# A change to a kernel

A Trainium2 kernel in Tile for eight cores. Each change is traced through the code before it is run; then its result is given, and at the end why.

## The reference

~~~python
import math
import jax, jax.numpy as jnp
from jax import lax
import numpy as np
D_MODEL = 2048
BATCH = 1
SEQ = 256
DEPTH = 1
CHUNK = 64
Q_BLOCK = 128
MIX_WIDTH = D_MODEL
MLA_HEADS = 8
MLA_Q_RANK = 512
MLA_KV_RANK = 256
MLA_NOPE_DIM = 128
MLA_ROPE_DIM = 64
MLA_V_DIM = 128
FOX_HEADS = 8
FOX_HEAD_DIM = 128
D_FF = 5632
MACARON_WEIGHT = 0.5
ROPE_THETA = 10000.0
EPS = 1e-6
N_MOD = 9
FOX_WIDTH = FOX_HEADS * FOX_HEAD_DIM
IN_SIZES = (MLA_Q_RANK, MLA_KV_RANK, MLA_ROPE_DIM, FOX_WIDTH, FOX_WIDTH, FOX_WIDTH, FOX_HEADS)
IN_WIDTH = sum(IN_SIZES)
IN_OFFSETS = tuple(int(v) for v in np.cumsum(IN_SIZES)[:-1])
kernel_name = "hybrid_mla_fox_macaron_adaln_block"
def rmsnorm(x, g):
    xf = x.astype(jnp.float32)
    xf = xf * lax.rsqrt(jnp.mean(xf * xf, axis=-1, keepdims=True) + EPS)
    return xf.astype(x.dtype) * g
def modulate(h, shift, scale):
    return h * (1 + scale[:, None, :]) + shift[:, None, :]
def swiglu(h, w_gate, w_up, w_down):
    return (jax.nn.silu(h @ w_gate) * (h @ w_up)) @ w_down
def rotary(x, pos):
    half = x.shape[-1] // 2
    inv = ROPE_THETA ** (-jnp.arange(half, dtype=jnp.float32) / half)
    ang = pos.astype(jnp.float32)[:, None] * inv[None, :]
    cos = jnp.cos(ang)[None, :, None, :].astype(x.dtype)
    sin = jnp.sin(ang)[None, :, None, :].astype(x.dtype)
    x1, x2 = x[..., :half], x[..., half:]
    return jnp.concatenate([x1 * cos - x2 * sin, x1 * sin + x2 * cos], axis=-1)
def blocked_attention(q, k, v, scale, logit_fn):
    S = q.shape[1]
    outs = []
    for i in range(S // Q_BLOCK):
        q0 = i * Q_BLOCK
        kv_len = q0 + Q_BLOCK
        s = jnp.einsum('bqhd,bkhd->bhqk', q[:, q0:kv_len], k[:, :kv_len]).astype(jnp.float32) * scale
        p = jax.nn.softmax(logit_fn(s, q0, kv_len), axis=-1)
        outs.append(jnp.einsum('bhqk,bkhd->bqhd', p.astype(v.dtype), v[:, :kv_len]))
    return jnp.concatenate(outs, axis=1)
def chunk_causal_logits(s, q0, kv_len):
    t = q0 + jnp.arange(Q_BLOCK)
    src = jnp.arange(kv_len)
    mask = (src[None, :] // CHUNK) <= (t[:, None] // CHUNK)
    return jnp.where(mask[None, None], s, -jnp.inf)
def hybrid_mixer(h, pos, w_in, b_forget, g_q_a, w_uq, g_kv_a, w_ukv, w_o):
    B, S, _ = h.shape
    proj = h @ w_in
    q_a, kv_a, k_pe, fq, fk, fv, f_logit = jnp.split(proj, IN_OFFSETS, axis=-1)
    q = (rmsnorm(q_a, g_q_a) @ w_uq).reshape(B, S, MLA_HEADS, MLA_NOPE_DIM + MLA_ROPE_DIM)
    kv = (rmsnorm(kv_a, g_kv_a) @ w_ukv).reshape(B, S, MLA_HEADS, MLA_NOPE_DIM + MLA_V_DIM)
    k_nope, v_mla = kv[..., :MLA_NOPE_DIM], kv[..., MLA_NOPE_DIM:]
    q_mla = jnp.concatenate([q[..., :MLA_NOPE_DIM], rotary(q[..., MLA_NOPE_DIM:], pos)], axis=-1)
    k_rope = rotary(k_pe[:, :, None, :], pos)
    k_mla = jnp.concatenate(
        [k_nope, jnp.broadcast_to(k_rope, (B, S, MLA_HEADS, MLA_ROPE_DIM))], axis=-1)
    o_mla = blocked_attention(q_mla, k_mla, v_mla,
                              1.0 / math.sqrt(MLA_NOPE_DIM + MLA_ROPE_DIM), chunk_causal_logits)
    log_f = jax.nn.log_sigmoid((f_logit + b_forget).astype(jnp.float32))
    cum = jnp.cumsum(log_f, axis=1).transpose(0, 2, 1)
    def fox_logits(s, q0, kv_len):
        bias = cum[:, :, q0:kv_len, None] - cum[:, :, None, :kv_len]
        t = q0 + jnp.arange(Q_BLOCK)
        mask = jnp.arange(kv_len)[None, :] <= t[:, None]
        return jnp.where(mask[None, None], s + bias, -jnp.inf)
    o_fox = blocked_attention(fq.reshape(B, S, FOX_HEADS, FOX_HEAD_DIM),
                              fk.reshape(B, S, FOX_HEADS, FOX_HEAD_DIM),
                              fv.reshape(B, S, FOX_HEADS, FOX_HEAD_DIM),
                              1.0 / math.sqrt(FOX_HEAD_DIM), fox_logits)
    o = jnp.concatenate([o_mla.reshape(B, S, MLA_HEADS * MLA_V_DIM),
                         o_fox.reshape(B, S, FOX_WIDTH)], axis=-1)
    return o @ w_o
def setup_float32(seed: int = 0) -> dict:
    key = jax.random.key(0)
    ks = jax.random.split(key, 32)
    f32 = jnp.float32
    L, D = DEPTH, D_MODEL
    def w(k, shape, fan_in, mult=1.0):
        return jax.random.normal(k, shape, f32) * (mult * fan_in ** -0.5)
    def gain(k, dim):
        return 1.0 + 0.05 * jax.random.normal(k, (L, dim), f32)
    return {
        "x": jax.random.normal(ks[0], (BATCH, SEQ, D), f32),
        "c": jax.random.normal(ks[1], (BATCH, D), f32),
        "w_ada": w(ks[2], (L, D, N_MOD * D), D, 0.5),
        "b_ada": 0.02 * jax.random.normal(ks[3], (L, N_MOD * D), f32),
        "g_ffn1_pre": gain(ks[4], D),
        "g_ffn1_post": gain(ks[5], D),
        "w1_gate": w(ks[6], (L, D, D_FF), D),
        "w1_up": w(ks[7], (L, D, D_FF), D),
        "w1_down": w(ks[8], (L, D_FF, D), D_FF),
        "g_mix_pre": gain(ks[9], D),
        "g_mix_post": gain(ks[10], D),
        "w_in": w(ks[11], (L, D, IN_WIDTH), D),
        "b_forget": jax.random.uniform(ks[12], (L, FOX_HEADS), f32, 1.0, 4.0),
        "g_q_a": gain(ks[13], MLA_Q_RANK),
        "w_uq": w(ks[14], (L, MLA_Q_RANK, MLA_HEADS * (MLA_NOPE_DIM + MLA_ROPE_DIM)), MLA_Q_RANK),
        "g_kv_a": gain(ks[15], MLA_KV_RANK),
        "w_ukv": w(ks[16], (L, MLA_KV_RANK, MLA_HEADS * (MLA_NOPE_DIM + MLA_V_DIM)), MLA_KV_RANK),
        "w_o": w(ks[17], (L, MIX_WIDTH, D), MIX_WIDTH),
        "g_ffn2_pre": gain(ks[18], D),
        "g_ffn2_post": gain(ks[19], D),
        "w2_gate": w(ks[20], (L, D, D_FF), D),
        "w2_up": w(ks[21], (L, D, D_FF), D),
        "w2_down": w(ks[22], (L, D_FF, D), D_FF),
    }
def reference_float32(x, c, w_ada, b_ada, g_ffn1_pre, g_ffn1_post, w1_gate, w1_up, w1_down,
              g_mix_pre, g_mix_post, w_in, b_forget, g_q_a, w_uq, g_kv_a, w_ukv, w_o,
              g_ffn2_pre, g_ffn2_post, w2_gate, w2_up, w2_down):
    pos = jnp.arange(x.shape[1])
    cond = jax.nn.silu(c)
    for l in range(DEPTH):
        mod = cond @ w_ada[l] + b_ada[l]
        sh1, sc1, gt1, sh2, sc2, gt2, sh3, sc3, gt3 = jnp.split(mod, N_MOD, axis=-1)
        h = modulate(rmsnorm(x, g_ffn1_pre[l]), sh1, sc1)
        y = rmsnorm(swiglu(h, w1_gate[l], w1_up[l], w1_down[l]), g_ffn1_post[l])
        x = x + MACARON_WEIGHT * gt1[:, None, :] * y
        h = modulate(rmsnorm(x, g_mix_pre[l]), sh2, sc2)
        y = hybrid_mixer(h, pos, w_in[l], b_forget[l], g_q_a[l], w_uq[l], g_kv_a[l], w_ukv[l], w_o[l])
        x = x + gt2[:, None, :] * rmsnorm(y, g_mix_post[l])
        h = modulate(rmsnorm(x, g_ffn2_pre[l]), sh3, sc3)
        y = rmsnorm(swiglu(h, w2_gate[l], w2_up[l], w2_down[l]), g_ffn2_post[l])
        x = x + MACARON_WEIGHT * gt3[:, None, :] * y
    return x
_drawn_inputs = setup_float32
def setup_float32(seed=0):
    import zlib
    import numpy as np
    out = dict(_drawn_inputs(seed))
    spreads = {}
    factors = {'g_ffn1_pre': 5.306,
     'g_ffn1_post': 6.992,
     'g_mix_pre': 3.447,
     'g_mix_post': 3.882,
     'g_q_a': 8.0,
     'g_kv_a': 6.447,
     'g_ffn2_pre': 5.647,
     'g_ffn2_post': 8.0}
    for name, (base, spread) in spreads.items():
        noise = np.random.default_rng([zlib.crc32(name.encode()), seed]).standard_normal(out[name].shape)
        drawn = base * np.exp(spread * noise) if base else spread * noise
        out[name] = __import__('jax').numpy.asarray(drawn.astype(out[name].dtype))
    for name, factor in factors.items():
        out[name] = (out[name] * factor).astype(out[name].dtype)
    return out
def setup_inputs():
    return {k: jnp.asarray(v).astype(jnp.bfloat16) for k, v in setup_float32(0).items()}
def reference(**inputs):
    out = reference_float32(**{k: v.astype(jnp.float32) for k, v in inputs.items()})
    return jax.tree.map(lambda v: v.astype(jnp.bfloat16), out)
~~~

## The kernel

This version passes the check below. Parts that the changes do not touch are left out, as marked.

~~~python
import math
import numpy as np
import ml_dtypes
import concourse.bass as bass
from concourse import mybir
F32 = mybir.dt.float32
BF = mybir.dt.bfloat16
FH = mybir.dt.float16
AF = mybir.ActivationFunctionType
OP = mybir.AluOpType
AX = mybir.AxisListType
P = 128
D = 2048
KD = 16
NF = 6
EPS = 1e-6
AHEAD = 2.35
NEG = -1e30
def input_shard_spec():
    a = ("core_a", "core_b", "hbm")
    spec = {}
    for n in ("w1_gate", "w1_up", "w2_gate", "w2_up"):
        spec[n] = (None, None, a)
    for n in ("w1_down", "w2_down"):
        spec[n] = (None, a, None)
    return spec
# ... lines 27 to 44 left out
def _sel():
    e = np.zeros((104, P))
    for i in range(64):
        e[40 + i, i] = 1.0
        e[40 + (i + 32) % 64, 64 + i] = 1.0
    return e.astype(np.float16)
def kernel(tc, ins, outs):
    nc = tc.nc
    out = outs[0]
    G = [list(range(8))]
# ... lines 55 to 58 left out
    with contextlib.ExitStack() as st:
# ... lines 60 to 62 left out
        w1p = st.enter_context(tc.sbuf_pool(name="w1p", bufs=1))
        pg = st.enter_context(tc.psum_pool(name="pg", bufs=3))
        py = st.enter_context(tc.psum_pool(name="py", bufs=2))
        ps = st.enter_context(tc.psum_pool(name="ps", bufs=3))
        def T(shape, dt, name):
            return sb.tile(shape, dt, name=name, tag=name)
        def W(shape, dt, name):
            return wk.tile(shape, dt, name=name, tag=name)
        def V(shape, dt, name):
            return w1p.tile(shape, dt, name=name, tag=name)
        nc.scalar.preload_act_table_set("natural_log_exp_and_others")
        epst = T([P, 1], F32, "epst")
        nc.vector.memset(epst[:], EPS)
        def rsqrt(o, i, scale):
            nc.scalar.activation(o, i, AF.Ln, bias=epst[:], scale=scale)
            nc.scalar.activation(o, o, AF.Exp, scale=-0.5)
        def silu_mul(o, g, u, n):
            e = W([P, P], F32, "sg")
            nc.scalar.activation(e[0:n, :], g, AF.Exp, scale=-1.0)
            nc.scalar.activation(e[0:n, :], e[0:n, :], AF.Ln, bias=1.0)
            nc.scalar.activation(e[0:n, :], e[0:n, :], AF.Exp, scale=-1.0)
            nc.vector.tensor_mul(e[0:n, :], e[0:n, :], g)
            nc.vector.tensor_mul(o, e[0:n, :], u)
        st.enter_context(tc.manual_schedule(engines={mybir.EngineType.PE, mybir.EngineType.SP, mybir.EngineType.DVE, mybir.EngineType.Activation, mybir.EngineType.Pool}))
        yrecv = [[T([P, 8, 256], FH, f"yrecv{i}{a}") for a in range(2)] for i in range(2)]
        hall = [[T([P, 8, 256], FH, f"hall{i}{a}") for a in range(2)] for i in range(2)]
        vsets = [[0, 1], [2, 4], [3], [5], [7, 6], [8]]
        modall = [T([P, 8, len(v) * 2], F32, f"modall{i}") for i, v in enumerate(vsets)]
        latall = [T([104, 8, P], FH, f"latall{a}") for a in range(2)]
        wf = T([P, 8, 16], BF, "wf")
        shared = [t[:] for l in (*yrecv, *hall) for t in l] + [t[:] for t in (*modall[:5], *latall, wf)]
        nsem = 5 + 8 + 4 + 2 + 1
        ccst = st.enter_context(contextlib.ExitStack())
        cc = ccst.enter_context(tc.collective(replica_groups=G, shared_outs=shared, sems=nsem))
        semi = iter(cc.sems)
        def gather(dst, src, pattern):
            s = next(semi)
            i = cc.remote_dma_broadcast_einops(dst, src, remote_sem=s, repeat=pattern)
            cc.wait_inc(s, i, acquire=[dst])
# ... lines 102 to 104 left out
        def load(dst, src):
# ... lines 106 to 109 left out
            for j, t in reversed(heavy):
                if acc >= AHEAD:
                    tc.add_manual_dep(i.ins, j.ins.name,
# ... lines 113 to 115 left out
            for gi in gates:
                tc.add_manual_dep(i.ins, gi.name, mybir.DependencyInfo(mybir.DependencyClass.Sync, mybir.DependencyReason.DATA), reason="gate")
            gates.clear()
            heavy.append((i, us))
            if tiny and len(heavy) > 16:
                tiny.pop(0)()
# ... lines 122 to 124 left out
        ident = cb[:, 0:P]
        identh_t = T([P, P], FH, "identh")
        nc.vector.tensor_copy(out=identh_t[:], in_=ident)
        identh = identh_t[:]
# ... lines 129 to 132 left out
        onesb = onesb_t[:]
        o256 = T([P, P], BF, "o256")
        nc.vector.memset(o256[:], 1.0 / 256)
        o512 = T([P, P], BF, "o512")
        nc.vector.memset(o512[:], 1.0 / 512)
        onesf_t = T([P, P], F32, "onesf")
        nc.vector.memset(onesf_t[:], 1.0)
# ... lines 140 to 147 left out
        x_tok = [wk.tile([P, D], BF, name="xtok", tag="big4") for a in range(2)]
# ... lines 149 to 154 left out
        def load_ada(j):
            tt = []
            for h in range(2):
                t = wad.tile([P, 8, 256], BF, name="wada", tag="wada")
                tt.append(t)
                for e in range(2):
                    r0 = h * 1024 + e * 512
                    src = ins["w_ada"][0, r0:r0 + 512, bass.ds(pid * 256 + j * D, 256)]
                    load(t[:, e * 4:(e + 1) * 4, :], src.rearrange("(k p) c -> p k c", p=P))
            return tt
# ... lines 165 to 169 left out
        nc.gpsimd.memset(wd[64:128, 2, :], 0.0)
        hT = [T([P, 6, P], FH, f"hT{a}") for a in range(2)]
        for a in range(2):
            nc.gpsimd.memset(hT[a][64:128, 2, :], 0.0)
        def load_gu(pre, nm, c0, n, t, off, kp):
            src = ins[f"{pre}_{nm}"][0, :, c0:c0 + n].rearrange("(k p) c -> p k c", p=P)
            for k in range(0, KD, kp):
                load(t[:, k:k + kp, off:off + n], src[:, k:k + kp, :])
        def load_d(pre, g):
            c = slice(g * 512, (g + 1) * 512)
            src = ins[f"{pre}_down"]
            load(wd[:, 0:2, c], src[0, 0:256, c].rearrange("(f p) c -> p f c", p=P))
            load(wd[0:64, 2, c], src[0, 256:320, c])
            load(wd[:, 3:5, c], src[0, 320:576, c].rearrange("(f p) c -> p f c", p=P))
            load(wd[:, 5, c], src[0, 576:704, c])
        def load_ffn(pre, ada=()):
            for pt in (("gate", 0, 320, wA, 0, 4), ("up", 0, 256, wB, 0, 4), ("up", 256, 448, wA, 320, 2), ("gate", 320, 384, wB, 256, 2)):
                load_gu(pre, *pt)
            for g in range(4):
                load_d(pre, g)
            for j in ada:
                wa[j] = load_ada(j)
# ... lines 192 to 197 left out
        cf = T([P, 2 * P], F32, "cf")
        sel = T([104, P], FH, "sel")
        sel_d = nc.inline_tensor(_sel(), name="seld")
        wfv = ins["w_in"][0, bass.ds(pid * 256, 256), 3904:3912].rearrange("(k p) c -> p k c", p=P)
        for d_, s_ in ((wfo[:], wfv), (bf_[0:1, 0:1], ins["b_forget"][0:1, bass.ds(pid, 1)]),
                       (glr[0:4, :], gq[0, 0:416].rearrange("(s p) -> s p", p=104)), (glr[4:5, 0:96], gq[0:1, 416:512]),
                       (glr[4:5, 96:104], gkv[0:1, 0:8]), (glr[5:7, :], gkv[0, 8:216].rearrange("(s p) -> s p", p=104)),
                       (glr[7:8, 0:40], gkv[0:1, 216:256]), (cf[:], cf_d[:, :]), (sel[:], sel_d[:, :])):
            tiny.append(lambda d_=d_, s_=s_: nc.sync.dma_start(out=d_, in_=s_))
        pT_ps = ps.tile([P, 112], BF, name="pT_ps", tag="ps")
        nc.tensor.transpose(pT_ps[:, 0:16], par[0:16, :], ident[0:16, 0:16])
        cond = T([P, 16], FH, "cond")
        ce = T([P, 16], F32, "ce")
        nc.scalar.activation(ce[:], pT_ps[:, 0:16], AF.Exp, scale=-1.0)
        nc.vector.tensor_scalar(out=ce[:], in0=ce[:], scalar1=1.0, scalar2=None, op0=OP.add)
        nc.vector.reciprocal(out=ce[:], in_=ce[:])
        nc.vector.tensor_mul(cond[:], ce[:], pT_ps[:, 0:16])
        pT2 = ps.tile([P, 112], BF, name="pT2", tag="ps")
# ... lines 216 to 219 left out
        def load_bias():
            bT = ps.tile([P, 2, 10], BF, name="bT", tag="ps")
            for c in range(2):
                nc.tensor.transpose(bT[:, c, 0:9], bown[:, c, :], ident[0:9, 0:9])
            nc.vector.tensor_copy(out=badaT[:].rearrange("p j c -> p c j"), in_=bT[:, :, 0:9])
        rope2 = cf[:, :]
        modown = {}
        def modvec(j):
            i = [i for i, v in enumerate(vsets) if j in v][0]
            if i not in modown:
                modown[i] = W([P, 2 * len(vsets[i])], F32, f"modown{i}")
            n = vsets[i].index(j)
            pm = ps.tile([P, 2], F32, name="pm", tag="ps")
            for c in range(2):
                for k in range(KD):
                    nc.tensor.matmul(pm[:, c:c + 1], lhsT=wa[j][k // 8][:, k % 8, c * P:(c + 1) * P],
                                     rhs=cond[:, k:k + 1], start=(k == 0), stop=(k == KD - 1))
            if j == 0:
                load_bias()
            nc.vector.tensor_add(modown[i][:, 2 * n:2 * n + 2], pm[:], badaT[:, j, :])
        def modsend(i):
            gather(modall[i][:], modown[i][:], "R p f -> S p R f")
        def mods(i):
            for j in vsets[i]:
                modvec(j)
            modsend(i)
        def mvec(j):
            for i, vs in enumerate(vsets):
                if j in vs:
                    n = vs.index(j)
                    return modall[i][:, :, 2 * n:2 * n + 2]
        def gain(i):
            return gains[:, i, :].rearrange("p (r c) -> p r c", c=2)
        def make_B(j_sc, gi, name):
            t = T([P, 8, 2], F32, name)
            nc.vector.scalar_tensor_tensor(out=t[:], in0=mvec(j_sc), scalar=1.0, in1=gain(gi), op0=OP.add, op1=OP.mult)
            return t[:].rearrange("p r c -> p (r c)")
        def make_A(j, gi, wgt, name):
            t = T([P, 8, 2], F32, name)
            nc.vector.scalar_tensor_tensor(out=t[:], in0=mvec(j), scalar=float(wgt), in1=gain(gi), op0=OP.mult, op1=OP.mult)
            return t[:].rearrange("p r c -> p (r c)")
        def make_S(j, name):
            t = T([P, 8, 2], F32, name)
            nc.vector.tensor_copy(out=t[:], in_=mvec(j))
            return t[:].rearrange("p r c -> p (r c)")
        xnT = [T([P, KD, P], FH, f"xnT{a}") for a in range(2)]
        h1 = xnT
        dgs = []
        for a in range(2):
            ss = W([P, 1], F32, "ss")
            junk = xnT[a][:].rearrange("p k t -> p (k t)").bitcast(BF)
            nc.scalar.activation(junk, x_tok[a][:], AF.Square, accum_out=ss[:])
            rs = W([P, 1], F32, "rs")
            rsqrt(rs[:], ss[:], 1.0 / D)
            dg = W([P, P], FH, "dg")
            nc.vector.tensor_scalar(out=dg[:], in0=ident, scalar1=rs[:], scalar2=None, op0=OP.mult)
            dgs.append(dg)
        def xprep(a, g):
            tp = py.tile([P, 4, P], F32, name="tp", tag="yp")
            for kk in range(4):
                k = g * 4 + kk
                nc.tensor.matmul(tp[:, kk, :], lhsT=x_tok[a][:, k * P:(k + 1) * P], rhs=dgs[a][:], start=True, stop=True)
            if g % 2 == 0:
                nc.scalar.copy(out=xnT[a][:, g * 4:(g + 1) * 4, :], in_=tp[:])
            else:
                nc.vector.tensor_copy(out=xnT[a][:, g * 4:(g + 1) * 4, :], in_=tp[:])
        xT = [T([P, KD, 16], F32, f"xT{a}") for a in range(2)]
        xx = [T([P, 16], F32, f"xx{a}") for a in range(2)]
        def own_x():
            tpo = ps.tile([P, KD, 32], BF, name="tpo", tag="ps")
            for k in range(KD):
                nc.tensor.transpose(tpo[:, k, :], xo[:, k * P:(k + 1) * P], ident[0:32, 0:32])
            for a in range(2):
                nc.vector.tensor_copy(out=xT[a][:], in_=tpo[:, :, a * 16:(a + 1) * 16])
        def colsums(sq, n):
            pst = ps.tile([P, n, 16], F32, name="pst", tag="ps")
            for k in range(KD):
                nc.tensor.matmul(pst[:], lhsT=onesb, rhs=sq[:, :, k, :], start=(k == 0), stop=(k == KD - 1))
            return pst
        def own_xx():
            for a in range(2):
                sq = w1p.tile([P, 1, KD, 16], BF, name="xsq", tag="s3")
                nc.scalar.activation(sq[:, 0, :, :], xT[a][:], AF.Square)
                pst = colsums(sq[:], 1)
                nc.vector.tensor_copy(out=xx[a][:], in_=pst[:, 0, :])
        def warm(n):
            t = py.tile([P, 4, P], F32, name="warm", tag="yp")
            for _ in range(n):
                nc.tensor.matmul(t[:].rearrange("p a b -> p (a b)"), lhsT=ident, rhs=x_tok[0][:, 0:512], start=True, stop=True)
        for g in range(4):
            xprep(0, g)
# ... lines 311 to 321 left out
        for a in range(2):
            for k in range(KD):
                if k % 4 == 2:
                    nc.scalar.activation(h1[a][:, k, :], xnT[a][:, k, :], AF.Identity, bias=S1[:, k:k + 1], scale=B1[:, k:k + 1])
                else:
                    (nc.gpsimd if k % 4 == 3 else nc.vector).tensor_scalar(
                        out=h1[a][:, k, :], in0=xnT[a][:, k, :], scalar1=B1[:, k:k + 1], scalar2=S1[:, k:k + 1], op0=OP.mult, op1=OP.add)
        def gate_up(f, hk, a):
            t = pg.tile([P, 2, P], F32, name="gu", tag="gu")
            gu_mm(f, hk, t, 0)
            gu_mm(f, hk, t, 1)
            gu_act(f, a, t)
        def gate_up_split(f, hk, a):
            t = pg.tile([P, 2, P], F32, name="gu", tag="gu")
            gu_mm(f, hk, t, 0)
            def rest():
                gu_mm(f, hk, t, 1)
                gu_act(f, a, t)
            return rest
        def gate_up2(hkf):
            tt = [pg.tile([P, 4, P], F32, name="gu2", tag="gu") for _ in range(2)]
            for a in range(2):
                for f in range(2):
                    gu_mm(f, hkf(a), tt[f][:, 2 * a:2 * a + 2, :], 0)
            for f in range(2):
                for a in range(2):
                    gu_mm(f, hkf(a), tt[f][:, 2 * a:2 * a + 2, :], 1)
                for a in range(2):
                    gu_act(f, a, tt[f][:, 2 * a:2 * a + 2, :])
        def gu_mm(f, hk, t, w):
            def mm(u, lf):
                for k in range(KD):
                    nc.tensor.matmul(t[:, u, :], lhsT=lf(k), rhs=hk(k), start=(k == 0), stop=(k == KD - 1))
            if f < 2:
                if w == 0:
                    mm(0, lambda k: wA[:, k, f * P:(f + 1) * P])
                else:
                    mm(1, lambda k: wB[:, k, f * P:(f + 1) * P])
            elif f == 2:
                if w == 0:
                    mm(0, lambda k: wA[:, k, 256:384])
            elif w == 0:
                mm(1, lambda k: wA[:, k, f * P:(f + 1) * P])
            else:
                mm(0, lambda k: wB[:, k, (f - 1) * P:f * P])
        def gu_act(f, a, t):
            if f == 2:
                silu_mul(hT[a][0:64, f, :], t[0:64, 0, :], t[64:128, 0, :], 64)
            else:
                silu_mul(hT[a][:, f, :], t[:, 0, :], t[:, 1, :], P)
        def proj_out(i, a, terms, fill=None, evac=None, step=2):
            ysend = wk.tile([P, 8, KD, 16], FH, name="ysend", tag="big4")
            for g in range(4):
                t = py.tile([P, 4, P], F32, name="yp", tag="yp")
# ... lines 376 to 380 left out
                dst = ysend[:, :, g * 4:(g + 1) * 4, :].rearrange("p s k t -> p k s t")
                (evac or (nc.scalar.copy if g % 2 == 0 else nc.vector.tensor_copy))(out=dst, in_=src)
                if g % step == step - 1:
                    k0, k1 = (g + 1 - step) * 4, (g + 1) * 4
                    s = next(semi)
                    o = yrecv[i][a][:, :, k0 * 16:k1 * 16]
                    inc = cc.remote_dma_broadcast_einops(o, ysend[:, :, k0:k1, :].rearrange("p s k t -> p s (k t)"),
                                                         remote_sem=s, rearrange="R p S f -> S p R f")
                    cc.wait_inc(s, inc, acquire=[o])
# ... lines 390 to 392 left out
        def go(g, n=1):
            for _ in range(n):
                next(g, None)
        def reduce_dve(yr):
            y = w1p.tile([P, KD, 16], F32, name="ysum", tag="xb")
            nc.vector.tensor_reduce(out=y[:].rearrange("p k t -> p (k t)"), in_=yr[:].rearrange("p r f -> p f r"),
                                    axis=AX.X, op=OP.add)
            return y
        def reduce(yr):
            yp = ps.tile([P, KD, 16], F32, name="ysum", tag="ps")
            for h in range(2):
                for r in range(8):
                    nc.tensor.matmul(yp[:, h * 8:(h + 1) * 8, :].rearrange("p k t -> p (k t)"), lhsT=identh,
                                     rhs=yr[:, r, h * 128:(h + 1) * 128], start=(r == 0), stop=(r == 7))
            return yp
        def bk(v):
            return v.unsqueeze(2).to_broadcast([P, KD, 16])
        def bt(v):
            return v.unsqueeze(1).to_broadcast([P, KD, 16])
        def exchange(yr, a, A, B, S, i):
            x, x2 = xT[a], xx[a]
            B = B() if callable(B) else B
            xb = V([P, KD, 16], F32, "xb")
            AB = W([P, KD], F32, "AB")
            nc.vector.tensor_mul(AB[:], A, B)
            nc.vector.tensor_mul(xb[:], x[:], bk(B))
            yield
            y = reduce(yr() if callable(yr) else yr)
            s3 = V([P, 3, KD, 16], BF, "s3")
            t = V([P, KD, 16], F32, "yA")
            tb = V([P, KD, 16], F32, "tb")
            yield
            nc.vector.tensor_mul(t[:], y[:], bk(A))
            nc.scalar.activation(s3[:, 0, :, :], y[:], AF.Square)
            nc.scalar.activation(s3[:, 2, :, :], t[:], AF.Square)
            nc.vector.tensor_mul(s3[:, 1, :, :], x[:], t[:])
            nc.vector.tensor_mul(tb[:], y[:], bk(AB[:]))
            yield
            pst = colsums(s3, 3)
            r = W([P, 16], F32, "r")
            rsqrt(r[:], pst[:, 0, :], 1.0 / D)
            u = W([P, 16], F32, "u")
            nc.vector.tensor_mul(u[:], pst[:, 2, :], r[:])
            nc.vector.scalar_tensor_tensor(out=u[:], in0=pst[:, 1, :], scalar=2.0, in1=u[:], op0=OP.mult, op1=OP.add)
            nc.vector.tensor_mul(u[:], u[:], r[:])
            nc.vector.tensor_add(x2[:], u[:], x2[:])
            r2 = W([P, 16], F32, "r2")
            rsqrt(r2[:], x2[:], 1.0 / D)
            yield
            nc.vector.tensor_mul(tb[:], tb[:], bt(r[:]))
            nc.vector.tensor_add(xb[:], xb[:], tb[:])
            nc.vector.tensor_mul(xb[:], xb[:], bt(r2[:]))
            ho = W([P, KD, 16], FH, "ho")
            nc.vector.tensor_add(ho[:], xb[:], bk(S() if callable(S) else S))
            gather(hall[i][a][:], ho[:].rearrange("p k t -> p (k t)"), "R p f -> S p R f")
            yield
            nc.vector.tensor_mul(t[:], t[:], bt(r[:]))
            nc.vector.tensor_add(x[:], x[:], t[:])
            yield
        def hk_of(i, a):
            v = hall[i][a][:].rearrange("p r (k t) -> p r k t", t=16)
            return lambda k: v[:, :, k, :]
        def down(i, a, fill=None, evac=None, step=2):
            return proj_out(i, a, [((lambda dk, f=f: wd[:, f, dk * P:(dk + 1) * P]), hT[a][:, f, :]) for f in range(6)], fill, evac, step)
        wi = T([P, KD, 512], BF, "wi")
        w_in = ins["w_in"]
        QS = [(s, slice(0, 96 if s == 4 else 104)) for s in range(5)]
        KVS = [(4, slice(96, 104)), (5, slice(0, 104)), (6, slice(0, 104)), (7, slice(0, 40))]
        nc.gpsimd.memset(wi[:, :, 105:128], 0.0)
        gl = T([104, 8], F32, "gl")
        def ld_in(c0, off, n, kp):
            src = w_in[0, :, off].rearrange("(k p) c -> p k c", p=P)
            for k in range(0, KD, kp):
                load(wi[:, k:k + kp, c0:c0 + n], src[:, k:k + kp, :])
        def load_lat():
            ld_in(1, bass.ds(pid * 104, 104), 104, 8)
        def load_fox(n):
            ld_in(128 + n * 128, bass.ds(pid * 128 + 832 + n * 1024, 128), 128, 4)
        wraw_t = []
        def load_up():
            wraw = wad.tile([P, 2048], BF, name="wraw", tag="wada")
            wq = wraw[:, 0:960].rearrange("p (s c) -> p s c", c=192)
            wk_ = wraw[:, 960:1984].rearrange("p (s c) -> p s c", c=256)
            v = ins["w_uq"][0, :, bass.ds(pid * 192, 192)]
            nc.sync.dma_start(out=wq[0:104, 0:4, :], in_=v[0:416].rearrange("(s p) c -> p s c", p=104))
            nc.sync.dma_start(out=wq[0:96, 4, :], in_=v[416:512])
            v = ins["w_ukv"][0, :, bass.ds(pid * 256, 256)]
            nc.sync.dma_start(out=wk_[96:104, 0, :], in_=v[0:8])
            nc.sync.dma_start(out=wk_[0:104, 1:3, :], in_=v[8:216].rearrange("(s p) c -> p s c", p=104))
            nc.sync.dma_start(out=wk_[0:40, 3, :], in_=v[216:256])
            wraw_t.extend([wq, wk_])
        wo = T([P, 2, D], BF, "wo")
        def load_wo():
            for n in range(2):
                for c in range(0, D, 1024):
                    load(wo[:, n, c:c + 1024], ins["w_o"][0, bass.ds(pid * 128 + n * 1024, 128), c:c + 1024])
        wuqt = []
        wkv = T([104, 4, 256], FH, "wkv")
        bsel = T([1, 1], F32, "bsel")
        def prep():
            wq, wk_ = wraw_t
            wuq = sb.tile([104, 5, 256], FH, name="wuq", tag="xnT0")
            wuqt.append(wuq)
            for s, rs in QS:
                nc.vector.tensor_scalar(out=wuq[rs, s, 0:192], in0=wq[rs, s, :], scalar1=gl[rs, s:s + 1], scalar2=None, op0=OP.mult)
            for rs, ss in ((slice(0, 104), slice(0, 4)), (slice(0, 96), slice(4, 5))):
                nc.vector.tensor_copy(out=wuq[rs, ss, 192:224], in_=wuq[rs, ss, 160:192])
                nc.vector.tensor_copy(out=wuq[rs, ss, 224:256], in_=wuq[rs, ss, 128:160])
            for s, rs in KVS:
                nc.vector.tensor_scalar(out=wkv[rs, s - 4, :], in0=wk_[rs, s - 4, :], scalar1=gl[rs, s:s + 1], scalar2=None, op0=OP.mult)
        def prep_g():
            gather(wf[:], wfo[:].rearrange("p k c -> p (k c)"), "R p f -> S p R f")
            tg = ps.tile([104, 8], BF, name="tg", tag="ps")
            nc.tensor.transpose(tg[:], glr[:], ident[0:8, 0:8])
            nc.vector.tensor_copy(out=gl[:], in_=tg[:])
        def prep_f():
            v = wf[:].rearrange("p r (k c) -> p (r k) c", c=8)
            nc.vector.tensor_copy(out=wi[:, :, 0:1], in_=v[:, :, bass.ds(pidv, 1)])
            nc.vector.tensor_copy(out=bsel[:], in_=bf_[0:1, 0:1])
        def h1k(a):
            return lambda k: h1[a][:, k, :]
        load_ffn("w1", (2, 4))
        load_up()
# ... lines 516 to 523 left out
        H = [h1k(0), h1k(1)]
        for a in range(2):
            for f in range(2):
                gate_up(f, H[a], a)
        for f in range(2, 6):
            gate_up(f, H[0], 0)
        prep_g()
        gate_up(2, H[1], 1)
        yrA = down(0, 0)
        modvec(2)
        modvec(4)
        modsend(1)
        gate_up(3, H[1], 1)
        A1, B2 = make_A(2, 1, 0.5, "A1"), make_B(4, 2, "B2")
        exA = exchange(yrA, 0, A1, B2, lambda: S2, 0)
        go(exA, 3)
        gate_up(4, H[1], 1)
        go(exA)
        modvec(3)
        modsend(2)
        S2 = make_S(3, "S2")
        go(exA)
        gate_up(5, H[1], 1)
        prep_f()
        prep()
        go(exA)
        kfT, vf, kn, kr, vm, lgf, nrow = [], [], [], [], [], [], []
        SCM = 1.0 / math.sqrt(192.0)
        SCF = 1.0 / math.sqrt(128.0)
        def softmax_p(S, n, scale):
            w = n * P
            mx = W([P, 1], F32, "mx")
            nc.vector.reduce_max(out=mx[:], in_=S[:, 0:w], axis=AX.X)
            nm = W([P, 1], F32, "nm")
            nc.vector.tensor_scalar(out=nm[:], in0=mx[:], scalar1=-scale, scalar2=None, op0=OP.mult)
            pr = V([P, 256], F32, "pr")
            sm = W([P, 1], F32, "sm")
            nc.scalar.activation(pr[:, 0:w], S[:, 0:w], AF.Exp, bias=nm[:], scale=scale, accum_out=sm[:])
            rc = W([P, 1], F32, "rc")
            nc.vector.reciprocal(out=rc[:], in_=sm[:])
            pb = W([P, 256], FH, "pb")
            nc.vector.tensor_scalar(out=pb[:, 0:w], in0=pr[:, 0:w], scalar1=rc[:], scalar2=None, op0=OP.mult)
            return pb
        def attend(pb, n, vs):
            pt = ps.tile([P, 2, P], FH, name="pt", tag="ps")
            for b in range(n):
                nc.tensor.transpose(pt[:, b, :], pb[:, b * P:(b + 1) * P], identh)
            pT = V([P, 2, P], FH, "pT")
            nc.vector.tensor_copy(out=pT[:, 0:n, :], in_=pt[:, 0:n, :])
            po = ps.tile([P, P], F32, name="po", tag="ps")
            for b in range(n):
                nc.tensor.matmul(po[:], lhsT=vs[b], rhs=pT[:, b, :], start=(b == 0), stop=(b == n - 1))
            oT = W([P, P], FH, "oT")
            nc.scalar.copy(out=oT[:], in_=po[:])
            return oT
        def mixer_half(a):
            hk = hk_of(0, a)
            def projT(c0, n):
                t = pg.tile([P, 2, P], F32, name="gu", tag="gu")
                for k in range(KD):
                    nc.tensor.matmul(t[0:n, 0, :], lhsT=wi[:, k, c0:c0 + n], rhs=hk(k), start=(k == 0), stop=(k == KD - 1))
                return t
            t = projT(0, 128)
            lat = V([105, P], FH, "lat")
            nc.vector.tensor_copy(out=lat[:], in_=t[0:105, 0, :])
            f96 = slice(0, 1)
            z = V([P, P], F32, "z")
            nc.vector.tensor_scalar(out=z[f96, :], in0=t[f96, 0, :], scalar1=bsel[f96, :], scalar2=None, op0=OP.add)
            gather(latall[a][:], lat[1:105, :], "R p f -> S p R f")
            yield
            t = projT(384, 128)
            vT = V([P, P], FH, "vT")
            nc.vector.tensor_copy(out=vT[:], in_=t[:, 0, :])
            tv = ps.tile([P, P], FH, name="tv", tag="ps")
            nc.tensor.transpose(tv[:], vT[:], identh)
            v = T([P, P], FH, f"vf{a}")
            nc.vector.tensor_copy(out=v[:], in_=tv[:])
            vf.append(v)
            yield
            az = V([P, P], F32, "az")
            nc.scalar.activation(az[f96, :], z[f96, :], AF.Abs)
            nc.scalar.activation(az[f96, :], az[f96, :], AF.Exp, scale=-1.0)
            nc.scalar.activation(az[f96, :], az[f96, :], AF.Ln, bias=1.0)
            nc.vector.scalar_tensor_tensor(out=z[f96, :], in0=z[f96, :], scalar=0.0, in1=az[f96, :], op0=OP.min, op1=OP.subtract)
            nc.vector.tensor_scalar(out=z[f96, :], in0=z[f96, :], scalar1=-math.sqrt(128.0), scalar2=None, op0=OP.mult)
            ncum = T([P, P], F32, f"ncum{a}")
            nc.vector.tensor_tensor_scan(out=ncum[f96, :], data0=onesf[f96, :], data1=z[f96, :],
                                         initial=0.0 if a == 0 else nrow[0][f96, P - 1:P], op0=OP.mult, op1=OP.add)
            nrow.append(ncum)
            t = projT(128, 128)
            qf = V([P, P], FH, "qf")
            nc.scalar.copy(out=qf[:], in_=t[:, 0, :])
            yield
            t = projT(256, 128)
            kf = T([P, P], FH, f"kf{a}")
            nc.scalar.copy(out=kf[:], in_=t[:, 0, :])
            kfT.append(kf)
            S = ps.tile([P, 256], F32, name="S", tag="ps")
            for b in range(a + 1):
                o = S[:, b * P:(b + 1) * P]
                nc.tensor.matmul(o, lhsT=qf[:], rhs=kfT[b][:], start=True, stop=False)
                if b == a:
                    nc.tensor.matmul(o, lhsT=ident, rhs=causalm, start=False, stop=False)
                nc.tensor.matmul(o, lhsT=onesf[f96, :], rhs=nrow[b][f96, :], start=False, stop=True)
            yield
            pbF = softmax_p(S, a + 1, SCF)
            yield
            L = latall[a]
            wuq = wuqt[0]
            sq = V([104, 8, P], BF, "lsq")
            nc.scalar.activation(sq[:, 4:8, :], L[:, 4:8, :], AF.Square)
            nc.vector.tensor_mul(sq[:, 0:4, :], L[:, 0:4, :], L[:, 0:4, :])
            t = pg.tile([P, 3, P], F32, name="pkv", tag="gu")
            tq = pg.tile([P, 2, P], F32, name="pq", tag="gu")
            pst = ps.tile([P, 2 * P + 1], F32, name="plat", tag="ps")
            nc.tensor.matmul(t[:, 2, :], lhsT=sel[:], rhs=L[:, 7, :], start=True, stop=True)
            for s, rs in KVS:
                nc.tensor.matmul(t[:, 0, :], lhsT=wkv[rs, s - 4, 0:P], rhs=L[rs, s, :], start=(s == 4), stop=(s == 7))
            for s, rs in KVS:
                nc.tensor.matmul(t[:, 1, :], lhsT=L[rs, s, :], rhs=wkv[rs, s - 4, P:2 * P], start=(s == 4), stop=(s == 7))
            for u in range(2):
                for s, rs in QS:
                    nc.tensor.matmul(tq[:, u, :], lhsT=wuq[rs, s, u * P:(u + 1) * P], rhs=L[rs, s, :], start=(s == 0), stop=(s == 4))
            for s, rs in KVS:
                nc.tensor.matmul(pst[:, 0:P], lhsT=o256[rs, :], rhs=sq[rs, s, :], start=(s == 4), stop=(s == 7))
            for s, rs in KVS:
                nc.tensor.matmul(pst[:, 2 * P:2 * P + 1], lhsT=sq[rs, s, :], rhs=o256[rs, 0:1], start=(s == 4), stop=(s == 7))
            for s, rs in QS:
                nc.tensor.matmul(pst[:, P:2 * P], lhsT=o512[rs, :], rhs=sq[rs, s, :], start=(s == 0), stop=(s == 4))
            k1 = w1p.tile([P, P], F32, name="k1", tag="az")
            nc.vector.tensor_mul(k1[:], t[:, 2, :], rope2[:, a * P:(a + 1) * P])
            kr_ = T([64, P], FH, f"kr{a}")
            nc.vector.tensor_add(kr_[:], k1[0:64, :], k1[64:128, :])
            kr.append(kr_)
            yield
            r = V([P, 2 * P + 1], F32, "lr")
            rsqrt(r[:], pst[:], 1.0)
            rr = V([P, P], F32, "rr")
            nc.vector.tensor_mul(rr[:], rope2[:, a * P:(a + 1) * P], r[:, P:2 * P])
            k_ = T([P, P], FH, f"kn{a}")
            nc.vector.tensor_mul(k_[:], t[:, 0, :], r[:, 0:P])
            kn.append(k_)
            v_ = T([P, P], FH, f"vm{a}")
            nc.scalar.activation(v_[:], t[:, 1, :], AF.Copy, scale=r[:, 2 * P:2 * P + 1])
            vm.append(v_)
            qm = V([P, P], FH, "qm")
            nc.vector.tensor_mul(qm[:], tq[:, 0, :], r[:, P:2 * P])
            rt = V([P, P], F32, "rt")
            nc.vector.tensor_mul(rt[:], tq[:, 1, :], rr[:])
            qr = V([64, P], FH, "qr")
            nc.vector.tensor_add(qr[:], rt[0:64, :], rt[64:128, :])
            yield
            oF = attend(pbF, a + 1, [t[:] for t in vf])
            yield
            S = ps.tile([P, 256], F32, name="S", tag="ps")
            for b in range(a + 1):
                o = S[:, b * P:(b + 1) * P]
                nc.tensor.matmul(o, lhsT=qm[:], rhs=kn[b][:], start=True, stop=False)
                if b == a:
                    nc.tensor.matmul(o, lhsT=ident, rhs=chunkm, start=False, stop=False)
                nc.tensor.matmul(o, lhsT=qr[:], rhs=kr[b][:], start=False, stop=True)
            yield
            pbM = softmax_p(S, a + 1, SCM)
            yield
            oM = attend(pbM, a + 1, [t[:] for t in vm])
            yield
            yr2[a] = proj_out(1, a, [((lambda dk: wo[:, 0, dk * P:(dk + 1) * P]), oM[:]),
                                     ((lambda dk: wo[:, 1, dk * P:(dk + 1) * P]), oF[:])], fillo.get(a))
            yield
        yr2 = [None, None]
        fillo = {}
        mA, mB = mixer_half(0), mixer_half(1)
        def fillB(g):
            if g == 1:
                go(mA)
        yrB = down(0, 1, fillB, evac=nc.scalar.copy)
        load_ffn("w2")
        wa[8] = load_ada(8)
        exB = exchange(yrB, 1, A1, B2, S2, 0)
        go(mA, 6 - 1)
        go(exB)
        go(mA, 1)
        go(mA, 1)
        go(exB)
        modvec(5)
        modsend(3)
        go(mA, 1)
        go(exB)
        modvec(7)
        modvec(6)
        modsend(4)
        go(mA, 2)
        fillo[0] = lambda g: go(exB) if g in (1, 3) else None
        go(mA, 1)
        A2 = make_A(5, 3, 1.0, "A2")
        B3, S3 = make_B(7, 4, "B3"), make_S(6, "S3")
        ex2A = exchange(yr2[0], 0, A2, B3, S3, 1)
        go(exB)
        go(ex2A, 3)
        go(mB)
        go(ex2A)
        go(mB)
        go(ex2A)
        go(mB, 3)
        go(ex2A)
        h20 = hk_of(1, 0)
        gate_up(0, h20, 0)
        go(mB, 3)
        gate_up(1, h20, 0)
        go(mB, 2)
        gate_up(2, h20, 0)
        go(mB, 1)
        gate_up(3, h20, 0)
        go(mB, 1)
        ex2B = exchange(yr2[1], 1, A2, B3, S3, 1)
        go(ex2B)
        gate_up(4, h20, 0)
        gate_up(5, h20, 0)
        go(ex2B, 3)
        go(ex2B, 3)
        ccst.close()
        yrecv.append([sb.tile([P, 8, 256], FH, name=f"yr2{a}", tag=f"yrecv0{a}") for a in range(2)])
        fin = sb.tile([P, 2, D], BF, name="fin", tag="wi")
        cc = ccst.enter_context(tc.collective(replica_groups=G, shared_outs=[fin[:], modall[5][:]] + [t[:] for t in yrecv[2]], sems=11))
        semi = iter(cc.sems)
        def final(yr, a, parts):
            kp = KD // parts
            sq = V([P, 3, KD, 16], BF, "s3")
            yA = V([P, KD, 16], F32, "yA")
            ys = ps.tile([P, KD, 16], F32, name="ysum", tag="ps")
            pst = ps.tile([P, 16], F32, name="pst", tag="ps")
            for h in range(parts):
                c = slice(h * kp, (h + 1) * kp)
                for r in range(8):
                    nc.tensor.matmul(ys[:, c, :].rearrange("p k t -> p (k t)"), lhsT=identh,
                                     rhs=yr[:, r, h * kp * 16:(h + 1) * kp * 16], start=(r == 0), stop=(r == 7))
                nc.scalar.activation(sq[:, 0, c, :], ys[:, c, :], AF.Square)
                nc.vector.tensor_mul(yA[:, c, :], ys[:, c, :], A3[:, c].unsqueeze(2).to_broadcast([P, kp, 16]))
            for k in range(KD):
                nc.tensor.matmul(pst[:], lhsT=onesb, rhs=sq[:, 0, k, :], start=(k == 0), stop=(k == KD - 1))
            r = W([P, 16], F32, "r")
            rsqrt(r[:], pst[:], 1.0 / D)
            yield
            xf = W([P, KD, 16], BF, "xf")
            ob = sb.tile([16, KD, P], BF, name="ob", tag="xo")
            for g in range(2):
                c = slice(g * 8, (g + 1) * 8)
                nc.vector.tensor_mul(yA[:, c, :], yA[:, c, :], r[:].unsqueeze(1).to_broadcast([P, 8, 16]))
                nc.vector.tensor_add(xf[:, c, :], yA[:, c, :], xT[a][:, c, :])
                tp = ps.tile([16, 8, P], BF, name="tpf", tag="ps")
                for kk in range(8):
                    nc.tensor.transpose(tp[:, kk, :], xf[:, g * 8 + kk, :], ident)
                if g == 0:
                    nc.scalar.copy(out=ob[:, c, :], in_=tp[:])
                else:
                    nc.vector.tensor_copy(out=ob[:, c, :], in_=tp[:])
                cols = slice(g * 1024, (g + 1) * 1024)
                gather(fin[:, a, cols], ob[:, c, :].rearrange("t k p -> t (k p)"), "R t f -> S (R t) f")
                nc.sync.dma_start(out=out[0, a * P:(a + 1) * P, cols], in_=fin[:, a, cols])
            yield
        gate_up(0, hk_of(1, 1), 1)
        yr = down(2, 0)
        mods(5)
        gate_up(1, hk_of(1, 1), 1)
        gate_up(2, hk_of(1, 1), 1)
        A3 = make_A(8, 5, 0.5, "A3")
        gate_up(3, hk_of(1, 1), 1)
        gate_up(4, hk_of(1, 1), 1)
        fA = final(yr, 0, 2)
        gate_up(5, hk_of(1, 1), 1)
        go(fA, 2)
        fB = final(down(2, 1, step=1), 1, 4)
        go(fB, 2)
~~~

## The check

Each version is built for the chip and then run in the instruction-level simulator with its race detector on. The run must end, and the outputs must be finite and agree with the reference within bounds. A version can fail by a data race, a semaphore race, a deadlock, NaN or inf, wrong values, a read of memory that it has not written, or a refusal by the build. The simulator fills memory that was never written with NaN and refuses most reads of bytes that still belong to an earlier tile. Tile gives a tile its slot at its first write; tiles of one tag take their slots in the order in which the code first writes them, while other ready work may be reordered; a deadlock over slots is found when the kernel is built.

## Change 1, to the kernel above

~~~diff
--- before.py
+++ after.py
@@ -600,6 +600,34 @@
             nc.vector.tensor_copy(out=v[:], in_=tv[:])
             vf.append(v)
             yield
+            L = latall[a]
+            wuq = wuqt[0]
+            sq = V([104, 8, P], BF, "lsq")
+            nc.scalar.activation(sq[:, 4:8, :], L[:, 4:8, :], AF.Square)
+            nc.vector.tensor_mul(sq[:, 0:4, :], L[:, 0:4, :], L[:, 0:4, :])
+            tk = pg.tile([P, 3, P], F32, name="pkv", tag="gu")
+            tq = pg.tile([P, 2, P], F32, name="pq", tag="gu")
+            pst = ps.tile([P, 2 * P + 1], F32, name="plat", tag="ps")
+            nc.tensor.matmul(tk[:, 2, :], lhsT=sel[:], rhs=L[:, 7, :], start=True, stop=True)
+            for s, rs in KVS:
+                nc.tensor.matmul(tk[:, 0, :], lhsT=wkv[rs, s - 4, 0:P], rhs=L[rs, s, :], start=(s == 4), stop=(s == 7))
+            for s, rs in KVS:
+                nc.tensor.matmul(tk[:, 1, :], lhsT=L[rs, s, :], rhs=wkv[rs, s - 4, P:2 * P], start=(s == 4), stop=(s == 7))
+            for u in range(2):
+                for s, rs in QS:
+                    nc.tensor.matmul(tq[:, u, :], lhsT=wuq[rs, s, u * P:(u + 1) * P], rhs=L[rs, s, :], start=(s == 0), stop=(s == 4))
+            for s, rs in KVS:
+                nc.tensor.matmul(pst[:, 0:P], lhsT=o256[rs, :], rhs=sq[rs, s, :], start=(s == 4), stop=(s == 7))
+            for s, rs in KVS:
+                nc.tensor.matmul(pst[:, 2 * P:2 * P + 1], lhsT=sq[rs, s, :], rhs=o256[rs, 0:1], start=(s == 4), stop=(s == 7))
+            for s, rs in QS:
+                nc.tensor.matmul(pst[:, P:2 * P], lhsT=o512[rs, :], rhs=sq[rs, s, :], start=(s == 0), stop=(s == 4))
+            k1 = w1p.tile([P, P], F32, name="k1", tag="az")
+            nc.vector.tensor_mul(k1[:], tk[:, 2, :], rope2[:, a * P:(a + 1) * P])
+            kr_ = T([64, P], FH, f"kr{a}")
+            nc.vector.tensor_add(kr_[:], k1[0:64, :], k1[64:128, :])
+            kr.append(kr_)
+            yield
             az = V([P, P], F32, "az")
             nc.scalar.activation(az[f96, :], z[f96, :], AF.Abs)
             nc.scalar.activation(az[f96, :], az[f96, :], AF.Exp, scale=-1.0)
@@ -626,45 +654,15 @@
                     nc.tensor.matmul(o, lhsT=ident, rhs=causalm, start=False, stop=False)
                 nc.tensor.matmul(o, lhsT=onesf[f96, :], rhs=nrow[b][f96, :], start=False, stop=True)
             yield
-            pbF = softmax_p(S, a + 1, SCF)
-            yield
-            L = latall[a]
-            wuq = wuqt[0]
-            sq = V([104, 8, P], BF, "lsq")
-            nc.scalar.activation(sq[:, 4:8, :], L[:, 4:8, :], AF.Square)
-            nc.vector.tensor_mul(sq[:, 0:4, :], L[:, 0:4, :], L[:, 0:4, :])
-            t = pg.tile([P, 3, P], F32, name="pkv", tag="gu")
-            tq = pg.tile([P, 2, P], F32, name="pq", tag="gu")
-            pst = ps.tile([P, 2 * P + 1], F32, name="plat", tag="ps")
-            nc.tensor.matmul(t[:, 2, :], lhsT=sel[:], rhs=L[:, 7, :], start=True, stop=True)
-            for s, rs in KVS:
-                nc.tensor.matmul(t[:, 0, :], lhsT=wkv[rs, s - 4, 0:P], rhs=L[rs, s, :], start=(s == 4), stop=(s == 7))
-            for s, rs in KVS:
-                nc.tensor.matmul(t[:, 1, :], lhsT=L[rs, s, :], rhs=wkv[rs, s - 4, P:2 * P], start=(s == 4), stop=(s == 7))
-            for u in range(2):
-                for s, rs in QS:
-                    nc.tensor.matmul(tq[:, u, :], lhsT=wuq[rs, s, u * P:(u + 1) * P], rhs=L[rs, s, :], start=(s == 0), stop=(s == 4))
-            for s, rs in KVS:
-                nc.tensor.matmul(pst[:, 0:P], lhsT=o256[rs, :], rhs=sq[rs, s, :], start=(s == 4), stop=(s == 7))
-            for s, rs in KVS:
-                nc.tensor.matmul(pst[:, 2 * P:2 * P + 1], lhsT=sq[rs, s, :], rhs=o256[rs, 0:1], start=(s == 4), stop=(s == 7))
-            for s, rs in QS:
-                nc.tensor.matmul(pst[:, P:2 * P], lhsT=o512[rs, :], rhs=sq[rs, s, :], start=(s == 0), stop=(s == 4))
-            k1 = w1p.tile([P, P], F32, name="k1", tag="az")
-            nc.vector.tensor_mul(k1[:], t[:, 2, :], rope2[:, a * P:(a + 1) * P])
-            kr_ = T([64, P], FH, f"kr{a}")
-            nc.vector.tensor_add(kr_[:], k1[0:64, :], k1[64:128, :])
-            kr.append(kr_)
-            yield
             r = V([P, 2 * P + 1], F32, "lr")
             rsqrt(r[:], pst[:], 1.0)
             rr = V([P, P], F32, "rr")
             nc.vector.tensor_mul(rr[:], rope2[:, a * P:(a + 1) * P], r[:, P:2 * P])
             k_ = T([P, P], FH, f"kn{a}")
-            nc.vector.tensor_mul(k_[:], t[:, 0, :], r[:, 0:P])
+            nc.vector.tensor_mul(k_[:], tk[:, 0, :], r[:, 0:P])
             kn.append(k_)
             v_ = T([P, P], FH, f"vm{a}")
-            nc.scalar.activation(v_[:], t[:, 1, :], AF.Copy, scale=r[:, 2 * P:2 * P + 1])
+            nc.scalar.activation(v_[:], tk[:, 1, :], AF.Copy, scale=r[:, 2 * P:2 * P + 1])
             vm.append(v_)
             qm = V([P, P], FH, "qm")
             nc.vector.tensor_mul(qm[:], tq[:, 0, :], r[:, P:2 * P])
@@ -673,8 +671,6 @@
             qr = V([64, P], FH, "qr")
             nc.vector.tensor_add(qr[:], rt[0:64, :], rt[64:128, :])
             yield
-            oF = attend(pbF, a + 1, [t[:] for t in vf])
-            yield
             S = ps.tile([P, 256], F32, name="S", tag="ps")
             for b in range(a + 1):
                 o = S[:, b * P:(b + 1) * P]
@@ -683,7 +679,11 @@
                     nc.tensor.matmul(o, lhsT=ident, rhs=chunkm, start=False, stop=False)
                 nc.tensor.matmul(o, lhsT=qr[:], rhs=kr[b][:], start=False, stop=True)
             yield
+            pbF = softmax_p(S, a + 1, SCF)
+            yield
             pbM = softmax_p(S, a + 1, SCM)
+            yield
+            oF = attend(pbF, a + 1, [t[:] for t in vf])
             yield
             oM = attend(pbM, a + 1, [t[:] for t in vm])
             yield
@@ -700,47 +700,41 @@
         load_ffn("w2")
         wa[8] = load_ada(8)
         exB = exchange(yrB, 1, A1, B2, S2, 0)
-        go(mA, 6 - 1)
-        go(exB)
-        go(mA, 1)
-        go(mA, 1)
-        go(exB)
+        go(mA, 9)
+        go(exB, 2)
         modvec(5)
         modsend(3)
         go(mA, 1)
         go(exB)
+        fillo[0] = lambda g: go(exB) if g in (1, 3) else None
+        go(mA, 1)
         modvec(7)
         modvec(6)
         modsend(4)
-        go(mA, 2)
-        fillo[0] = lambda g: go(exB) if g in (1, 3) else None
-        go(mA, 1)
+        go(exB)
         A2 = make_A(5, 3, 1.0, "A2")
         B3, S3 = make_B(7, 4, "B3"), make_S(6, "S3")
         ex2A = exchange(yr2[0], 0, A2, B3, S3, 1)
-        go(exB)
-        go(ex2A, 3)
+        go(ex2A, 4)
         go(mB)
         go(ex2A)
-        go(mB)
+        go(mB, 4)
         go(ex2A)
-        go(mB, 3)
-        go(ex2A)
-        h20 = hk_of(1, 0)
+        h20, h21 = hk_of(1, 0), hk_of(1, 1)
         gate_up(0, h20, 0)
-        go(mB, 3)
+        go(mB, 4)
         gate_up(1, h20, 0)
         go(mB, 2)
         gate_up(2, h20, 0)
         go(mB, 1)
         gate_up(3, h20, 0)
-        go(mB, 1)
         ex2B = exchange(yr2[1], 1, A2, B3, S3, 1)
         go(ex2B)
         gate_up(4, h20, 0)
+        go(ex2B, 2)
         gate_up(5, h20, 0)
-        go(ex2B, 3)
-        go(ex2B, 3)
+        go(ex2B, 2)
+        go(ex2B)
         ccst.close()
         yrecv.append([sb.tile([P, 8, 256], FH, name=f"yr2{a}", tag=f"yrecv0{a}") for a in range(2)])
         fin = sb.tile([P, 2, D], BF, name="fin", tag="wi")
@@ -781,16 +775,15 @@
                 gather(fin[:, a, cols], ob[:, c, :].rearrange("t k p -> t (k p)"), "R t f -> S (R t) f")
                 nc.sync.dma_start(out=out[0, a * P:(a + 1) * P, cols], in_=fin[:, a, cols])
             yield
-        gate_up(0, hk_of(1, 1), 1)
         yr = down(2, 0)
+        for f in range(3):
+            gate_up(f, h21, 1)
         mods(5)
-        gate_up(1, hk_of(1, 1), 1)
-        gate_up(2, hk_of(1, 1), 1)
         A3 = make_A(8, 5, 0.5, "A3")
-        gate_up(3, hk_of(1, 1), 1)
-        gate_up(4, hk_of(1, 1), 1)
+        gate_up(3, h21, 1)
+        gate_up(4, h21, 1)
         fA = final(yr, 0, 2)
-        gate_up(5, hk_of(1, 1), 1)
-        go(fA, 2)
-        fB = final(down(2, 1, step=1), 1, 4)
+        gate_up(5, h21, 1)
+        go(fA)
+        fB = final(down(2, 1, lambda g: go(fA) if g == 0 else None, step=1), 1, 4)
         go(fB, 2)
~~~

### Trace

1. Hunks in order.
 - `mixer_half`: the latent block (`lsq`, `pkv`, `pq`, `plat`, `k1`, `kr`) moves ahead of `az`; its `t` becomes `tk`. Tags `gu`, `ps`, `az`, `lsq`.
 - The old copy and `pbF = softmax_p(S, a + 1, SCF)` leave their place after the first scores; readers of `t[:, 0/1, :]` become `tk`.
 - `oF = attend(pbF, ...)` moves down; `pbF = softmax_p(...)` now stands after the second `S = ps.tile(...)`, in front of `pbM`. Tags `ps`, `pb`, `pr`, `pT`.
 - Driver: the `go` counts of `mA`, `mB`, `exB`, `ex2A`, `ex2B` change; `h21` is a new view of `hall[1][1]`.
 - Tail: `down(2, 0)` precedes the second-half `gate_up` calls; `mods(5)` moves; `fA`'s second stage runs as a fill of `down(2, 1)`.

2. Moved latent block: are its inputs written? `L = latall[a]` comes from the gather at the end of stage 1, whose `cc.wait_inc(s, i, acquire=[dst])` orders the readers. `wuqt[0]` and `wkv` come from `prep()`, called before `yrB = down(0, 1, fillB, ...)`. `sel` and `rope2` are loaded far earlier. `KVS` and `QS` cover the row ranges as before. Every input has its writer.

3. Does `tk`, held longer, exhaust `gu` (3 buffers)? `pkv` and `pq` take two slots at stage 3 and are last read at stage 6 (`nc.scalar.activation(v_[:], tk[:, 1, :]...`, `rt`). In between, `projT(128, 128)` and `projT(256, 128)` each take the third slot, and each is freed by its own `nc.scalar.copy`. For `mB`, `go(mB, 4)` stops at stage 5, then `gate_up(0, h20, 0)` takes the third slot, read by `silu_mul` with nothing from `mB` needed. Three slots serve. The rename also keeps `projT`'s `t` from replacing the latent tile before its readers.

4. `ps` has 3 buffers. `plat` lives from stage 3 to `rsqrt(r[:], pst[:], 1.0)` in stage 6. In that window the Fox `S` takes one slot; for `mB` `ex2A` runs only stages 5 and 6 there, neither of which allocates in `ps`, and `gate_up` uses `pg`. `exB` stage 2 holds `ysum` while `modvec(5)` takes `pm` (read at once by the add) and `attend` for `oM` takes `pt` and `po`. That is `ysum` and one of `pt` and `po` live at a time once `pm` is read, since the first write of `po` reads `pT`. No wait leads back to itself.

5. `az` and `k1` share a one-buffer tag. Now `k1` is first: written, read by `kr_`'s add, then `az` is written. `kr_`'s add needs nothing from `az`, so the wait ends. `z` is written in stage 1 and still read in stage 4; no other `z` tile is created before `mB` starts, by which time `mA` is finished.

6. Stage counts. New `mixer_half` yields: 1 lat, 2 `vT`, 3 latent, 4 `qf`, 5 Fox scores, 6 `lr`, 7 second scores, 8 `pbF`, 9 `pbM`, 10 `oF`, 11 `oM`, 12 output. `mA`: 1 in `fillB`, then 9, 1, 1 = 12, and `fillo[0]` is set before the twelfth. `mB`: 1+4+4+2+1 = 12, so `yr2[1]` exists at `ex2B`. `exB`: 2+1, two in the fill, 1 = 6. `ex2A`: 4+1+1 = 6. `ex2B`: 1+2+2+1 = 6. `exB` stage 5 gathers `hall[0][1]` before `mB` begins. `hall[1][0]` is gathered by `ex2A` stage 5 before `gate_up(0, h20, 0)`. `exchange`'s one-buffer tags `xb`, `yA`, `tb`, `s3` pass from `exB` to `ex2A` only after `exB` ends.

7. Can `pbF` and `pbM` be live together? Both are `W` tiles of tag `pb`, and `pbM` is now written before `attend(pbF, ...)`. The buffer count of `wk` is on an omitted line. However, `oF` and `oM` share tag `oT` and both are read by the same `proj_out`; with one buffer, `oM` could never be written in the passing code, so `wk` has at least two. `pr` has one buffer but is read inside each `softmax_p`. The two probabilities fit.

8. Which tile does the moved softmax read? Stage 5 writes `S = ps.tile([P, 256], F32, name="S", tag="ps")` with `lhsT=qf[:], rhs=kfT[b][:]`, `causalm` and the `nrow` bias. Stage 7 executes `S = ps.tile([P, 256], F32, name="S", tag="ps")` again, with `qm`, `kn`, `chunkm`, `qr`, `kr`. A generator's local name survives a yield, but this second assignment rebinds it. Stage 8's `pbF = softmax_p(S, a + 1, SCF)` therefore receives the MLA score tile, as does stage 9's `pbM = softmax_p(S, a + 1, SCM)`. No line kept the Fox tile under another name.

9. Consequence by hand. For `a = 0`, `pbF` is softmax of 128 columns of q_mla·k_mla with `chunkm`, scaled by 1/sqrt(128); the Fox dot products, causal mask and forget bias never enter. The passing code used stage 5's tile. For `a = 1` the same holds over 256 columns. The stage 5 tile is written and then read by nobody, so its slot is released after its matmuls; this neither blocks nor reads stale bytes. Are the substituted numbers finite? `nm` is minus the maximum times the same scale, so every exponent is at most 0 and each row sum at least about 1. `attend(pbF, ..., vf)` then mixes the Fox values with MLA weights. `chunkm` also admits later tokens within a 64-token chunk, which the Fox mask forbids. Every core's Fox head is affected.

10. Does the error reach the output? `oF[:]` is multiplied by `wo[:, 1, ...]`, and all cores' partial sums are added, so half of the 2048 mixer inputs are wrong. The result passes `g_mix_post` (scaled by 3.882) into `x` and on into the second FFN. The error is a substantial share of the mixer term, not a rounding effect.

11. Tail. Second collective semaphores: `down(2, 0)` 2, `mods(5)` 1, `fA` 2, `down(2, 1, step=1)` 4, `fB` 2: total 11, matching `sems=11`. The order is the same on all cores. `down(2, 0)` reads `hT[0]`, complete after `gate_up(5, h20, 0)`. `A3` follows `mods(5)` and precedes `final`. `h21` is only a view; `ex2B` stage 5 gathers its bytes before use. `fA`'s second stage takes one `ps` slot per trip, while `down` uses `py`. How `fill` is called lies partly in omitted lines of `proj_out`; `fillB` shows the same one-argument form.

12. Weighing: slots, semaphores and first writes close on the printed lines. One fault is certain on every schedule: `S` is rebound before the Fox softmax, giving finite Fox probabilities taken from MLA scores. The run should complete and the comparison with the reference should fail.

Verdict before the run: it gives wrong values (chance of passing: 2 in 100).

### Result

The version gave wrong values.

~~~text
AssertionError: relative error 4.734886e-01 > 2e-2
assert 0.4734886490061462 < 0.02
~~~

## Trying a fix

Step 8 found this fault: the second S assignment rebinds the Fox scores before pbF. The message's 0.4734886 against 0.02 is step 10's substantial output error. The Fox tile needs its own name, SF, through stage 8; moving pbF earlier would undo the intended order.

~~~diff
--- before.py
+++ after.py
@@ -647,7 +647,7 @@
             nc.scalar.copy(out=kf[:], in_=t[:, 0, :])
             kfT.append(kf)
-            S = ps.tile([P, 256], F32, name="S", tag="ps")
+            SF = ps.tile([P, 256], F32, name="SF", tag="ps")
             for b in range(a + 1):
-                o = S[:, b * P:(b + 1) * P]
+                o = SF[:, b * P:(b + 1) * P]
                 nc.tensor.matmul(o, lhsT=qf[:], rhs=kfT[b][:], start=True, stop=False)
                 if b == a:
@@ -680,5 +680,5 @@
                 nc.tensor.matmul(o, lhsT=qr[:], rhs=kr[b][:], start=False, stop=True)
             yield
-            pbF = softmax_p(S, a + 1, SCF)
+            pbF = softmax_p(SF, a + 1, SCF)
             yield
             pbM = softmax_p(S, a + 1, SCM)
~~~

Each softmax now reads its own scores. SF holds a ps slot from stage 5 to stage 8, beside plat until stage 6 and beside S from stage 7, so at most two of three slots are held. Neither exB nor ex2A allocates in ps inside that window. Both pb tiles are live together, which likely fits wk. The other names carried over yields are not rebound. Chance of passing: 91 in 100.

The patched version passed the check.

The run confirms that the outputs meet the bound with `SF` live until stage 8, and that the three slots of `ps` and the buffers of `wk`, whose count stands on a left-out line and was only inferred in the forecast, suffice; the patched version was not run on a chip. The patch cures the fault. It adds no wait for its own sake and gives up no part of the change, only the early release of one `ps` slot. No other printed place needs mending.

## Why change 1 failed

The rule comes from the code: a Python name means its latest binding when the instruction is traced, and a generator keeps only that binding across a yield. Before the change the Fox softmax stood between the two assignments of `S`, and that order alone protected it. The emitted program itself reads the wrong tile, so a chip would compute the same wrong result (not run).

The trace in hindsight. The verdict before the run was right. Step 8 decided it by following the name `S` across the yields to its second assignment; steps 9 and 10 carried it to a finite, large error. One detail of step 4 is false: `ex2A` stage 5 runs before `go(mB, 4)`, so only its stage 6 falls between the write of `plat` in `mB` and its last read. Neither stage allocates in `ps`, so that does not change the conclusion. Step 7 inferred the buffer count of `wk`, whose line is left out, and step 11 left the call of `fill` to omitted lines of `proj_out`. The patched version differs from the failing one only in the name `SF`, so its pass settles those doubts for the check, along with the slot questions of steps 3 and 4. Its Fox tile stays live until stage 8, longer than in the failing version, and the build still accepted it.

To carry over. When a consumer is moved past other code in a generator or long function, check that every name it reads is not rebound in between; here a second `S = ps.tile(...)` silently changed the softmax's operand.
